# A change to a kernel

A Trainium2 kernel in raw Bass. Each change is traced through the code before it is run; then its result is given, and at the end why.

## The inputs

From the reference program:

~~~python
D_MODEL = 1024
BATCH = 1
SEQ = 512
DEPTH = 1
HEAD_DIM = 64
NSA_HEADS = 8
NSA_GROUPS = 2
NSA_REP = NSA_HEADS // NSA_GROUPS
CMP_BLOCK = 32
CMP_STRIDE = 16
CMP_HIDDEN = 256
SEL_BLOCK = 64
SEL_TOPK = 16
NSA_WINDOW = 512
NSA_QBLOCK = 128
SWA_HEADS = 8
SWA_KV_HEADS = 2
SWA_REP = SWA_HEADS // SWA_KV_HEADS
SWA_WINDOW = 128
SWA_QBLOCK = 128
D_FF = 4 * D_MODEL
NUM_BUCKETS = 32
MAX_DISTANCE = 1024
N_BIAS_HEADS = NSA_HEADS + SWA_HEADS
RMS_EPS = 1e-6
NSA_Q_DIM = NSA_HEADS * HEAD_DIM
NSA_KV_DIM = NSA_GROUPS * HEAD_DIM
SWA_Q_DIM = SWA_HEADS * HEAD_DIM
SWA_KV_DIM = SWA_KV_HEADS * HEAD_DIM
IN_SIZES = (NSA_Q_DIM,) + (NSA_KV_DIM,) * 6 + (3 * NSA_HEADS, SWA_Q_DIM, SWA_KV_DIM, SWA_KV_DIM, D_MODEL, D_MODEL)
IN_DIM = int(sum(IN_SIZES))
IN_OFFSETS = tuple(int(o) for o in np.cumsum(IN_SIZES)[:-1])
DEPTH_2 = 2
GRID_W = 64
CTX_LEN = 256
A_HEADS = D_MODEL // (2 * HEAD_DIM)
A_WIDTH = A_HEADS * 2 * HEAD_DIM
A_IN_WIDTH = 4 * A_WIDTH
B_KV_HEADS = 4
def setup_inputs(seed=0):
    out = dict(first_inputs(seed))
    for name, value in second_inputs(seed + 1).items():
        if name != "x":
            out[name + "_2"] = value
    return out
def setup_inputs(seed=0):
    import zlib
    import numpy as np
    out = dict(_drawn_inputs(seed))
    spreads = {}
    factors = {'attn_sinks': 8.0,
     'b_mod_2': 7.546,
     'norm_g_2': 7.92,
     'a_lambda_q1_2': 8.0,
     'a_lambda_k1_2': 200.0,
     'a_lambda_q2_2': 3.334,
     'a_lambda_k2_2': 2.982,
     'a_subln_g_2': 8.0,
     'b_sink_2': 8.0,
     'final_g_2': 20.784}
    for name, (base, spread) in spreads.items():
        noise = np.random.default_rng([zlib.crc32(name.encode()), seed]).standard_normal(out[name].shape)
        drawn = base * np.exp(spread * noise) if base else spread * noise
        out[name] = jnp.asarray(drawn.astype(out[name].dtype))
    for name, factor in factors.items():
        out[name] = (out[name] * factor).astype(out[name].dtype)
    return out
~~~

## The kernel

This version passes the check below. Parts that the changes do not touch are left out, as marked.

~~~python
from contextlib import ExitStack
import concourse.bass as bass
from concourse import mybir
F32 = mybir.dt.float32
F32R = mybir.dt.float32r
ALU = mybir.AluOpType
ACT = mybir.ActivationFunctionType
AX = mybir.AxisListType
P = 128
D = 1024
KT = D // P
S = 512
C = 256
SC = S + C
QT = S // P
HD = 64
REP = 4
NCMP = 31
# ... lines 19 to 26 left out
SPL = 2
# ... lines 28 to 33 left out
N_UP = 8
N_OUT = 8
N_MLP = 64
N_MOD = 48
N_A = 32
# ... lines 39 to 41 left out
U_UP = U_G + N_G
U_OUT = U_UP + N_UP
U_MLP = U_OUT + N_OUT
U_A = U_MLP + N_MLP
U_AO = U_A + N_A
U_AO_LAST = U_AO + N_OUT
# ... lines 48 to 50 left out
ATT_ORDER = [0, 1, 10, 11, 12, 2, 13, 3, 14, 4, 15, 5, 16, 6, 17, 7, 18, 8, 23, 9, 24, 19, 20, 21, 22]
U_TURN = 22
# ... lines 53 to 59 stand in the diff
SQ_ADDED = 5
SHUFFLE = [(i + 16) % 32 for i in range(32)]
def build(nc, t, out):
    base = 16512
    KB = 1024
    with ExitStack() as ctx:
        def at(name, kb, shape, dt=F32):
            return nc.alloc_sbuf_tensor_at(name, shape, dt, offset=base + int(kb * KB))
        def sem(name):
            return ctx.enter_context(nc.semaphore(name))
        raw = at("raw", 0, [P, RAW, KT, P])
        w_h = at("w_h", 16, [P, SPL, KT, P], F32R)
# ... lines 72 to 81 stand in the diff
        rstd = at("rstd", c0 + 4.5, [P, SC])
        sq = at("sq", c0 + 7.5, [P, 2, SC])
        sqsum = at("sqsum", c0 + 13.5, [P, SC])
        z = c0 + 16.5
        o_ = [0]
        def sm(n):
            a = small[:, o_[0]:o_[0] + n]
            o_[0] += n
            return a
        gains = sm(56).rearrange("p (g k) -> p g k", g=7)
        bmod = sm(48)
        mod = sm(96).rearrange("p (c v) -> p c v", v=2)
# ... lines 94 to 100 left out
        subs = sm(1)
        eps_t = sm(1)
        seps_t = sm(1)
        negm = sm(8)
        sums = sm(8)
        rs = sm(8)
# ... lines 107 to 112 stand in the diff
        dev = sm(7)
        rcol = sm(6)
        varc = sm(4)
        epsc = sm(4)
        mulx = sm(32).rearrange("p (l v k) -> p l v k", l=2, v=2)
# ... lines 118 to 158 left out
        f_t = at("f_t", z + 32, [P, KT, S])
# ... lines 160 to 164 left out
        crow = at("crow", z + 56, [P, 2, D])
        ctanh = at("ctanh", z + 48, [P, 2, D])
# ... lines 167 to 172 stand in the diff
        a_k = at("a_k", z + 51, [P, SC])
        a_qh = at("a_qh", z + 24, [P, SC], F32R)
# ... lines 175 to 177 left out
        a_g = [at("a_g0", z + 54, [P, SC]), at("a_g1", z + 30, [P, SC])]
        ao_t = at("ao_t", z + 48, [P, 2, SC])
        a_vT = at("a_vT", z + 33, [P, SC])
# ... lines 181 to 191 left out
        a_pt2 = at("a_pt2", c0 + 7.5, [P, 2, C])
        a_v = at("a_v", c0 + 13.5, [P, 6, P])
        b_q = at("b_q", z, [P, 8, S])
        b_k = at("b_k", z + 16, [P, 2, SC])
        b_qh = at("b_qh", z, [P, 8, S], F32R)
# ... lines 197 to 203 stand in the diff
        bm0 = at("bm0", z + 44, [P, 512])
        bm1 = at("bm1", z + 46, [P, 640])
# ... lines 206 to 212 left out
        ps = ctx.enter_context(nc.psum_tensor("ps", [P, 8, 512], F32))
        cps = ps[:, 4:8].rearrange("p (v b) c -> p v (b c)", v=2)
        def pair(n):
            return ps[:, 2 * n:2 * n + 2].rearrange("p b c -> p (b c)")
# ... lines 217 to 223 left out
        unit = sem("unit")
# ... lines 225 to 239 left out
        v_self = sem("v_self")
# ... lines 241 to 249 left out
        def done(ins):
            Own.n += 1
            ins.then_inc(v_self, 1)
        def settle(v):
            v.wait_ge(v_self, Own.n)
# ... lines 255 to 260 stand in the diff
            n = u % SPL_ATT
            return (w_h[:, n], w_l[:, n]) if n < 2 else (w_h2[:, n - 2], w_l2[:, n - 2])
        def split_high(act, u, i=None, step=0):
            if u >= U_END and i is None:
                return
            v = lambda c: c if i is None else i * step + c
            assert step % RAW == 0
            act.wait_ge(raw_in[u % RAW], 16 * (u // RAW + 1) if i is None else i * (16 * step // RAW) + 16 * (u // RAW + 1))
            if u < N_ATT + 1:
                if u >= SPL_ATT:
                    act.wait_ge(unit, u - SPL_ATT + 1)
            elif i is None and U_OUT + 4 <= u <= U_MLP + 2:
# ... lines 273 to 278 stand in the diff
        def load_unit(sp, u, src, i=None, step=0):
            if u >= RAW:
                sp.wait_ge(w_lo, u - RAW + 1 if i is None else i * step + (u - RAW + 1))
                if u - RAW < N_SHARED:
                    sp.wait_ge(w_lo2, u - RAW + 1)
            sp.dma_start(raw[:, u % RAW], src).then_inc(raw_in[u % RAW], 16)
        def products(u, parts, k0=0, k1=KT, first=True, last=True, ready=None):
            for k in range(k0, k1):
                if ready:
                    ready(k)
                for wi, w in enumerate(split(u)):
                    for o, xh, xl in parts:
                        mm = nc.tensor.matmul(o, w[:, k], xh(k), start=(first and k == k0 and wi == 0),
                                              stop=(last and k == k1 - 1 and wi == 1))
                    if wi == 0:
                        for o, xh, xl in parts:
                            mm = nc.tensor.matmul(o, w[:, k], xl(k), start=False, stop=False)
            return mm
        def split_ready(pe, u, i=None, step=0):
            pe.wait_ge(w_lo, u + 1 if i is None else i * step + (u + 1))
            if u < N_SHARED:
                pe.wait_ge(w_lo2, u + 1)
        def unit_done(eng, u, i=None, step=0):
            eng.wait_ge(unit, u + 1 if i is None else i * step + (u + 1))
        NORM_SEMS = ["src", "sq", "add", "mm", "ln", "rc", "r", "t", "hi", "lo"]
        class Norm:
            sems = {n: sem("norm_" + n) for n in NORM_SEMS}
            ends = dict.fromkeys(NORM_SEMS, 0)
            def __init__(self, **counts):
                self.base = dict(Norm.ends)
                for n in NORM_SEMS:
                    Norm.ends[n] += counts.get(n, 1 if n in ("mm", "ln", "rc", "r") else 8)
                self.src, self.sq, self.add, self.mm, self.ln, self.rc, self.r, self.t, self.hi, self.lo = \
                    [Norm.sems[n] for n in NORM_SEMS]
            def wait(self, eng, name, count):
                eng.wait_ge(Norm.sems[name], self.base[name] + count)
# ... lines 315 to 325 left out
        def sum_features(pe, nm, n, bank, added=KT):
# ... lines 327 to 331 left out
        def make_rstd(act, nm, n, bank):
            nm.wait(act, "mm", 1)
            src = ps[:, bank:bank + 2].rearrange("p b c -> p (b c)")[:, 0:n]
# ... lines 335 to 337 left out
        def column_sums(src, bank, n, first, last):
            for b in range(n // P):
                mm = nc.tensor.matmul(ps[:, bank, b:b + 1], src[:, b * P:(b + 1) * P], ones[:, 0:1],
                                      start=(first and b == 0), stop=(last and b == n // P - 1))
            return mm
        def root(act, nm, bank, n):
            nm.wait(act, "mm", 1)
            nc.scalar.activation(dev[:, 0:n // P], ps[:, bank, 0:n // P], ACT.Sqrt, bias=eps_t[:], scale=1.0 / D).then_inc(nm.ln, 1)
        def invert(v, nm, n):
            nm.wait(v, "ln", 1)
            nc.vector.reciprocal(rcol[:, 0:n // P], dev[:, 0:n // P]).then_inc(nm.rc, 1)
        def spread(bank, b0, b1):
            for b in range(b0, b1):
                mm = nc.tensor.matmul(ps[:, bank, (b - b0) * P:(b - b0 + 1) * P], rcol[:, b:b + 1].to_broadcast([P, P]), ident[:],
                                      start=True, stop=True)
            return mm
        none = dict(src=0, t=0, hi=0, lo=0)
        nm1 = Norm(src=0, t=0, rc=0)
        nm2a = Norm(**none, sq=0, add=KT + 1)
# ... lines 357 to 368 stand in the diff
        cvec = sem("cvec")
# ... lines 370 to 394 left out
        ml_f = sem("ml_f")
# ... lines 396 to 398 left out
        c_tanh = sem("c_tanh")
# ... lines 400 to 406 stand in the diff
                eng.wait_ge(ha[name], i * (2 * per) + (c * per + k))
            elif c * per + k > 0:
                eng.wait_ge(ha[name], c * per + k)
# ... lines 410 to 433 left out
        def attn_scores(pe, A, n, heads=range(REP)):
# ... lines 435 to 437 left out
            for r in heads[::2]:
# ... lines 439 to 442 left out
                last = len(st["forms"]) - 1
# ... lines 444 to 642 left out
        def steps1():
            out = []
            for i in range(QT):
# ... lines 646 to 667 left out
                for rp in range(2):
                    out.append(dict(q=lambda j, qs=qs, rp=rp: q_s[halves(j % 2), 2 * rp + j // 2, qs],
# ... lines 670 to 674 left out
                                    first=True, end=True, last=(rp == 1), dst=(o1h[:, REP:8, qs], o1l[:, REP:8, qs]), gate=None,
                                    sink=lambda x, rp=rp: by_head(x[:, 0:8])[:, 2 * rp:2 * rp + 2, :], clamp=False))
            return out
        def steps2():
            out = []
            for kt in range(2):
                for i in range(QT):
                    qs = slice(i * P, (i + 1) * P)
                    lo, hi = max(i - 1, 0), min(i + 2, QT)
# ... lines 684 to 686 left out
                    for rp in range(2):
                        keys = lambda b, h, kt, lo, hi: [(C, b[halves(h), kt, S:SC]), (S, b[halves(h), kt, lo * P:hi * P])]
                        out.append(dict(q=lambda j, qs=qs, kt=kt, rp=rp: b_qh[halves(j % 2), kt * REP + 2 * rp + j // 2, qs],
# ... lines 690 to 698 left out
                                        first=True, end=True, last=(rp == 1),
                                        dst=(x1h[:, ts, qs], x1l[:, ts, qs], b_g[:, ts, qs], o_view(ot[:, :])), gate=None,
# ... lines 701 to 708 left out
        def gate_tiles(pe, x):
            for y in (2 * x, 2 * x + 1):
# ... lines 711 to 716 left out
                mm = products(u, [(ps[:, 5], lambda k: x1h[:, k, :], lambda k: x1l[:, k, :])], k, k + 1,
                              first=(k == 0), last=(k == KT - 1))
# ... lines 719 to 819 left out
        def _(g):
            def low(u, i=None, step=4):
                g.wait_ge(w_hi, u + 1 if i is None else i * step + (u + 1))
                ks = slice(0, half) if u < N_SHARED else slice(0, KT)
                h, l = split(u)
                nc.gpsimd.tensor_tensor(l[:, ks], raw[:, u % RAW, ks], h[:, ks].bitcast(F32),
                                        ALU.subtract).then_inc(w_lo, 1)
            for u in range(U_G + 2):
                low(u)
            for j in range(N_G):
                g.wait_ge(g_copy, j + 1)
                nc.gpsimd.tensor_tensor(g_stage[:, j % 3, :], g_stage[:, j % 3, :], rstd[:, 0:S], ALU.mult).then_inc(g_norm, 1)
                low(U_G + j + 2)
            def lows(u0, u1):
                head = (u1 - u0) % 4
                for u in range(u0, u0 + head):
                    low(u)
                with g.Fori(0, (u1 - u0 - head) // 4) as i:
                    for j in range(4):
                        low(u0 + head + j, i)
            for u in range(U_UP + 2, U_MLP):
                low(u)
            with g.Fori(0, 4) as i:
                for j in range(16):
                    low(U_MLP + j, i, 16)
            lows(U_A, U_AO + 1)
            g.wait_ge(ha["lo"], KT - 2)
            low(U_AO + 1)
            for j in range(N_OUT):
                g.wait_ge(ao_ev, j + 1)
                nc.gpsimd.tensor_tensor(hc[:, j, :], hc[:, j, :], ao_t[:, j % 2, :], ALU.add).then_inc(ao_add, 1)
                if j < N_OUT - 1:
                    low(U_AO + j + 2)
            def add_squares(nm, n, a, b):
                for m in range(1, n):
                    nm.wait(g, "sq", m + 1)
                    if m == 1:
                        nc.gpsimd.tensor_tensor(sqsum[:, a:b], sq[:, 0, a:b], sq[:, 1, a:b], ALU.add).then_inc(nm.add, 1)
                    else:
                        nm.wait(g, "add", m - 1)
                        nc.gpsimd.tensor_tensor(sqsum[:, a:b], sqsum[:, a:b], sq[:, m % 2, a:b], ALU.add).then_inc(nm.add, 1)
# ... lines 861 to 871 left out
        def _(pe):
# ... lines 873 to 891 left out
            for u in range(N_ATT):
                src = ATT_ORDER[u]
                split_ready(pe, u)
                if not IS_CMP[u]:
# ... lines 896 to 898 left out
                    if u == 0:
                        for k in range(KT):
                            nm1.wait(pe, "lo", k + 1)
                            mm = products(u, [(ps[:, 0], lambda k: x1h[:, k, :], lambda k: x1l[:, k, :])], k, k + 1,
                                          first=(k == 0), last=(k == KT - 1))
# ... lines 904 to 1003 left out
            column_sums(sumh, 6, S, True, True).then_inc(nm2b.mm, 1)
            mlp(3, range(3, 5))
            nm3c.wait(pe, "add", KT)
            column_sums(sqsum[:, S:SC], 4, C, True, True).then_inc(nm3c.mm, 1)
            mlp(3, range(5, 8))
# ... lines 1009 to 1051 stand in the diff
                    j, k = divmod(x, KT)
# ... lines 1053 to 1065 stand in the diff
            def out_parts(b):
                return [(ps[:, 2 * b], lambda k: x2h[:, k, 0:S], lambda k: x2l[:, k, 0:S]),
                        (ps[:, 2 * b + 1, 0:C], lambda k: x2h[:, k, S:SC], lambda k: x2l[:, k, S:SC])]
# ... lines 1069 to 1107 left out
            def attend(head, more):
                i, c = head
                pos = [0]
                def dense(n):
                    if more:
                        project((i, c + 1), pos[0], n)
                    else:
                        partial_out(pos[0], n)
                    pos[0] += n
# ... lines 1117 to 1129 left out
                def turns(qt):
# ... lines 1131 to 1134 left out
                        wait_head(pe, "te", head, 6, qt)
                    for b in range(6 if qt < QT else 2):
# ... lines 1137 to 1159 stand in the diff
                    mm = nc.tensor.matmul(ps[:, 6], a_v[:, b, :], a_pt[:, b, :], start=(b == 0), stop=(b == 5))
                if not more:
                    dense(3)
                turns(5)
                if more:
# ... lines 1165 to 1170 left out
                wait_head(pe, "sl", head, 1, 1)
                for x, part in enumerate((a_sqh, a_sql)):
                    nc.tensor.matmul(ps[:, 4], ones_r[:], part[:, 0:S], start=(x == 0), stop=(x == 1))
                    mm = nc.tensor.matmul(ps[:, 5, 0:C], ones_r[:], part[:, S:SC], start=(x == 0), stop=(x == 1))
                mm.then_inc(ha["st"], 1)
# ... lines 1176 to 1182 stand in the diff
            last_out()
            end_phase(pe, "ao")
            begin_after(pe, "ao")
            def b_parts(u):
                parts = [(ps[:, gate_bank(u)], lambda k: x2h[:, k, 0:S], lambda k: x2l[:, k, 0:S])]
# ... lines 1188 to 1190 left out
            staggered(pe, U_B, lambda k: nm4.wait(pe, "lo", k + 1), b_parts)
# ... lines 1192 to 1240 left out
        def _(act):
# ... lines 1242 to 1257 left out
            for u in range(N_ATT):
# ... lines 1259 to 1265 left out
                if u in (0, 1):
                    act.wait_ge(raw_ev, u + 1)
                    for g in range(2):
                        for op in range(2):
                            src = vT[g * HD:(g + 1) * HD, u].rearrange("p (t o) -> p t o", o=2)[:, :, op]
# ... lines 1271 to 1321 left out
            def shift_tile(k, l, buf, w):
                a, b = ((0, S), (S, SC))[w]
                return nc.scalar.activation(x2h[:, k, a:b], buf[:, k % 2, a:b], ACT.Identity, bias=mod[:, l * 24 + k, w:w + 1])
            def mlp(i, first, last):
                for j in range(16):
# ... lines 1327 to 1352 left out
                    elif j < 4:
                        for c in (2 * j, 2 * j + 1):
                            if c >= 2:
                                nm3c.wait(act, "add", c - 1)
                            nc.scalar.activation(sq[:, c % 2, S:SC], hc[:, c, S:SC], ACT.Square).then_inc(nm3c.sq, 1)
# ... lines 1358 to 1360 left out
            act.wait_ge(ctx_in, 16)
# ... lines 1362 to 1389 stand in the diff
                    nc.scalar.activation(a_k[:], src, ACT.Copy).then_inc(ha["k"], 1)
                elif j == 2:
# ... lines 1392 to 1403 stand in the diff
                    act.wait_ge(ao_add, j - 1)
                gcol = mod[:, 16 + j, :]
                for w, a, b in ((0, 0, S), (1, S, SC)):
                    ins = nc.scalar.activation(ao_t[:, j % 2, a:b], pair(0)[:, a:b], ACT.Copy, scale=gcol[:, w:w + 1])
# ... lines 1408 to 1411 left out
            def output_rstd(head):
                wait_head(act, "st", head, 1, 1)
                nc.scalar.activation(rstd[:], pair(2)[:, 0:SC], ACT.Ln, bias=seps_t[:], scale=1.0 / P).then_inc(ha["ln"], 1)
                wait_head(act, "ln", head, 1, 1)
                nc.scalar.activation(rstd[:], rstd[:], ACT.Exp, scale=-0.5).then_inc(ha["r"], 1)
            def attend(head, more):
# ... lines 1418 to 1425 left out
                def turned(qt):
                    wait_head(act, "t", head, 6, qt + 1)
                    if qt < QT:
                        nc.scalar.activation(a_pt[:, :, qt * P:(qt + 1) * P],
                                             pair(2)[:, 0:SC].rearrange("p (b q) -> p b q", b=6), ACT.Copy).then_inc(ha["te"], 1)
                    else:
                        nc.scalar.activation(a_pt2[:, :, (qt - QT) * P:(qt - QT + 1) * P],
                                             pair(2)[:, 0:C].rearrange("p (b q) -> p b q", b=2), ACT.Copy).then_inc(ha["te"], 1)
# ... lines 1434 to 1439 stand in the diff
                exps(0, 1)
                if not more:
                    high(KT - 2)
                wait_head(act, "vt", head, 1, 1)
# ... lines 1444 to 1452 stand in the diff
                        exps(qt + 2, 0)
                        if qt == 2 and more:
                            take((i, c + 1), 1, True)
                        exps(qt + 2, 1)
                    if qt == 5 and more:
# ... lines 1458 to 1465 left out
                nc.scalar.activation(a_sq[:], pair(3)[:, 0:SC], ACT.Square).then_inc(ha["sq"], 1)
                if more:
# ... lines 1468 to 1475 stand in the diff
            take_out(7)
            end_phase(act, "heads")
            for m in range(N_OUT):
# ... lines 1479 to 1481 left out
                nc.scalar.activation(sq4[m], hc[:, m, 0:S], ACT.Square).then_inc(nm4.sq, 1)
# ... lines 1483 to 1541 left out
        def _(v):
# ... lines 1543 to 1591 left out
            for u in range(N_ATT):
# ... lines 1593 to 1601 left out
                if u in (0, 1):
# ... lines 1603 to 1605 left out
                    for g in range(2):
                        for op in range(2):
                            v.wait_ge(f_hi, 6 * u + 4)
                            src = vT[g * HD:(g + 1) * HD, u].rearrange("p (t o) -> p t o", o=2)[:, :, op]
# ... lines 1610 to 1675 left out
            for m in range(N_UP):
# ... lines 1677 to 1682 left out
                for h in range(2):
                    ins = nc.vector.scalar_tensor_tensor(out=tg[m][:, h, :], in0=tg[m][:, h, :], scalar=1.0,
# ... lines 1685 to 1712 left out
            scaled = []
# ... lines 1714 to 1749 left out
            def mlp(i, first, last):
                for j in range(16):
# ... lines 1752 to 1758 left out
                    if last and j == 7:
                        invert(v, nm3c, C)
                    if last and k >= 0:
                        if k == 0:
# ... lines 1763 to 1768 stand in the diff
                    unit_done(v, U_MLP + j, i, 16)
                    if j < 8:
# ... lines 1771 to 1774 left out
                        nc.vector.tensor_tensor(m_l[:, j, :], msq[:, j % 2, :], m_h[:, j, :].bitcast(F32),
                                                ALU.subtract).then_inc(ml_lo, 1)
                        v.wait_ge(ml_lo, i * 8 + (j + 1))
                        nc.vector.memset(esk[:, 0:1], 0.0).then_inc(ml_f, 1)
# ... lines 1779 to 1798 left out
                    if not last:
# ... lines 1800 to 1802 left out
                        for w in range(2):
                            v.wait_ge(mod_mul, i * 32 + (2 * c + w + 2))
                            nc.vector.memset(tick[:, w:w + 1], 0.0)
                            nc.vector.tensor_tensor_reduce(
                                out=terms[:], in0=mraw[:, c % MRAW].rearrange("p k m -> p (k m)"), in1=cps[:, w, :],
                                scale=0.5, scalar=0.0, op0=ALU.mult, op1=ALU.add,
# ... lines 1809 to 1830 left out
                                           op1=ALU.add).then_inc(varf_ok, 1)
# ... lines 1832 to 1846 stand in the diff
                    for w in ws:
                        ins = low_tile(k, l, buf, w)
                    ins.then_inc(nm.lo, 1)
                nm.wait(v, "r", 1)
                for k in range(KT):
                    if k >= 2:
                        nm.wait(v, "lo", k - 1)
                    for w in ws:
                        ins = x_tile(k, l, buf, w)
                    ins.then_inc(nm.t, 1)
# ... lines 1857 to 1864 stand in the diff
                wait_head(v, ready, head, 1, 1)
                if head[1] and n == 0:
                    wait_head(v, "t", (head[0], head[1] - 1), 6, 4)
                wait_head(v, "ro", head, 2, n)
# ... lines 1869 to 1877 left out
                nc.vector.tensor_tensor(l[:], x[:], h[:].bitcast(F32), ALU.subtract).then_inc(ha["ro"], 1)
            def gate_up(head):
                g = a_g[head[1] % 2]
                wait_head(v, "gt", head, 1, 1)
                nc.vector.scalar_tensor_tensor(out=g[:], in0=g[:], scalar=1.0, in1=pair(0)[:, 0:SC], op0=ALU.add,
                                               op1=ALU.mult).then_inc(ha["g"], 1)
            def gated(head):
# ... lines 1885 to 1887 left out
                nc.vector.tensor_tensor(g[:], g[:], pair(3)[:, 0:SC], ALU.mult).then_inc(ha["on"], 1)
                wait_head(v, "ro", (head[0], min(head[1] + 1, 7)), 2, 2)
                nc.vector.tensor_copy(a_sqh[:], a_sq[:]).then_inc(ha["sh"], 1)
                wait_head(v, "sh", head, 1, 1)
                nc.vector.tensor_tensor(a_sql[:], a_sq[:], a_sqh[:].bitcast(F32), ALU.subtract).then_inc(ha["sl"], 1)
            def output(head):
                i, c = head
                wait_head(v, "r", head, 1, 1)
                wait_head(v, "on", head, 1, 1)
                dst = o2[:, c, :] if i is None else o2[:, bass.ds(i * 2 + c, 1), :].rearrange("p a s -> p (a s)")
                nc.vector.scalar_tensor_tensor(out=dst, in0=a_g[c % 2][:], scalar=subs, in1=rstd[:], op0=ALU.mult,
# ... lines 1899 to 1911 stand in the diff
                    n = SC if qt < QT else C
# ... lines 1913 to 1951 left out
                if more:
                    rotate((i, c + 1), 0, "q")
                    rotate((i, c + 1), 1, "k")
                gated(head)
# ... lines 1956 to 1964 stand in the diff
            end_phase(v, "heads")
# ... lines 1966 to 1990 left out
            for u in range(N_B - 3):
# ... lines 1992 to 1999 left out
                if u < 10:
                    x = ps[:, gate_bank(u)]
                    scale = -0.125 if u < 8 else 1.0
# ... lines 2003 to 2087 left out
def kernel(x, norm_mix_pre, norm_mix_post, norm_mlp_pre, norm_mlp_post, w_in, cmp_pos_k, cmp_w1_k, cmp_w2_k, cmp_pos_v,
# ... lines 2089 to 2129 left out
    gains = np.stack([np.asarray(norm_mix_pre)[0], np.asarray(norm_mix_post)[0], np.asarray(norm_mlp_pre)[0],
# ... lines 2131 to 2153 left out
~~~

## The check

Each version is built for the chip and then run in the instruction-level simulator with its race detector on. The run must end, and the outputs must be finite and agree with the reference within bounds. A version can fail by a data race, a semaphore race, a deadlock, NaN or inf, wrong values, a read of memory that it has not written, or a refusal by the build. The simulator fills memory that was never written with NaN and refuses most reads of bytes that still belong to an earlier tile.

## Change 1, to the kernel above

~~~diff
--- before.py
+++ after.py
@@ -53,7 +53,7 @@
 U_CPRE = [ATT_ORDER.index(5) + 1, ATT_ORDER.index(9) + 1]
 IS_CMP = [2 <= s < 10 for s in ATT_ORDER]
 PLAIN = [sum(not c for c in IS_CMP[:u]) for u in range(N_ATT + 1)]
-THIRD = {U_OUT + 4: 2, U_OUT + 5: (U_OUT + 2) % SPL, U_OUT + 6: (U_OUT + 3) % SPL, U_OUT + 7: 2, U_MLP + 2: 2}
+THIRD = {U_OUT + 4: 2, U_OUT + 5: (U_OUT + 2) % SPL, U_OUT + 6: (U_OUT + 3) % SPL, U_OUT + 7: 2, U_MLP + 2: 2, U_A + 2: 3}
 G_MIX_PRE, G_MIX_POST, G_MLP_PRE, G_MLP_POST, G_A, G_B, G_FINAL = range(7)
 LAG = 6
 FIN = 6
@@ -72,10 +72,11 @@
         w_l = at("w_l", 24, [P, SPL, KT, P], F32R)
         x1h = at("x1h", 32, [P, KT, S], F32R)
         x1l = at("x1l", 48, [P, KT, S], F32R)
-        x2h = at("x2h", 32, [P, KT, SC], F32R)
-        x2l = at("x2l", 56, [P, KT, SC], F32R)
-        hc = at("hc", 80, [P, KT, SC])
-        c0 = 104
+        SCX = SC + 4
+        x2h = at("x2h", 32, [P, KT, SCX], F32R)
+        x2l = at("x2l", 56.125, [P, KT, SCX], F32R)
+        hc = at("hc", 80.25, [P, KT, SC])
+        c0 = 104.25
         ident = at("ident", c0, [P, P])
         ones = at("ones", c0 + 0.5, [P, P])
         small = at("small", c0 + 1, [P, 896])
@@ -107,6 +108,7 @@
         wgt = sm(8)
         esk = sm(8)
         spare = sm(1)
+        shifted = sm(4)
         mcol = sm(32).rearrange("p (c v) -> p c v", v=2)
         zero = sm(1)
         tick = sm(3)
@@ -167,6 +169,10 @@
         terms = at("terms", z + 64, [P, D])
         xn2 = at("xn2", z + 64, [P, 2, SC])
         xn3 = at("xn3", z + 70, [P, 2, SC])
+        xph = at("xph", z, [P, KT, S], F32R)
+        xpl = at("xpl", z + 70, [P, KT, S], F32R)
+        w_h4 = at("w_h4", z + 16, [P, KT, P], F32R)
+        w_l4 = at("w_l4", z + 20, [P, KT, P], F32R)
         sumh = at("sumh", z + 68, [P, S])
         o2 = at("o2", z, [P, KT, SC])
         a_q = at("a_q", z + 48, [P, SC])
@@ -197,7 +203,7 @@
         b_kh = at("b_kh", z + 16, [P, 2, SC], F32R)
         b_kl = at("b_kl", c0 + 7.5, [P, 2, SC], F32R)
         b_ql = [at(f"b_ql{n}", o, [P, 2, C], F32R)[:] for n, o in enumerate((z + 82.5, z + 84.5, c0 + 4.5, c0 + 13.5))]
-        hcr = at("hcr", 80, [P, KT, SC], F32R)
+        hcr = at("hcr", 80.25, [P, KT, SC], F32R)
         b_ql += [hcr[:, 2 * n:2 * n + 2, S:SC] for n in range(4)]
         b_v = at("b_v", z + 22, [P, 6, 256])
         b_g = at("b_g", z + 28, [P, 8, S])
@@ -255,6 +261,8 @@
         def split(u):
             if THIRD.get(u) == 2:
                 return w_h3[:], w_l3[:]
+            if THIRD.get(u) == 3:
+                return w_h4[:], w_l4[:]
             if u >= N_ATT:
                 n = THIRD.get(u, u % SPL)
                 return w_h[:, n], w_l[:, n]
@@ -273,6 +281,8 @@
                 act.wait_ge(unit, u - 2)
                 if u == U_OUT + 4:
                     act.wait_ge(up_free, 4)
+            elif i is None and u == U_A + 2:
+                act.wait_ge(unit, U_A)
             else:
                 act.wait_ge(unit, v(u - SPL + 1))
             nc.scalar.activation(split(u)[0], raw[:, u % RAW], ACT.Copy).then_inc(w_hi, 1)
@@ -357,12 +367,14 @@
         nm2b = Norm(t=0, ln=0, rc=0, r=0)
         nm3c = Norm(src=0)
         nm3a = Norm(**none, add=KT - 1)
+        nm3p = Norm(src=0, sq=0, add=0, mm=0, ln=0, rc=0, r=0, t=0)
         nm3b = Norm(add=0, mm=0)
         nm4 = Norm(src=0, add=SQ_ADDED - 1)
         nm4c = Norm(src=0, add=KT - 1)
         nm5 = Norm(src=0, add=KT - 1, r=2, t=FIN, hi=0, lo=0)
         sq4 = [sq[:, m % 2, 0:S] for m in range(SQ_ADDED + 1)] + [sqx[:], rstd[:, 0:S]]
         n3_sum = sem("n3_sum")
+        n3_r = sem("n3_r")
         fin_g = sem("fin_g")
         fin_r = sem("fin_r")
         fin_t = sem("fin_t")
@@ -400,7 +412,7 @@
         mod_ev = sem("mod_ev")
         ha = {n: sem("ha_" + n) for n in
               ["q", "k", "v", "g", "gt", "rope", "ro", "vt", "ve", "s", "m", "e", "a", "t", "te", "pv", "sq", "st",
-               "ln", "r", "o", "hi", "lo", "w", "c", "on", "sh", "sl", "ones"]}
+               "ln", "r", "o", "hi", "lo", "w", "c", "on", "sh", "sl", "ones", "em"]}
         def wait_head(eng, name, head, per, k):
             i, c = head
             if i is not None:
@@ -1009,43 +1021,47 @@
             nm3c.wait(pe, "rc", 1)
             spread(5, 0, 2).then_inc(nm3c.r, 1)
             mlp(3, range(8, 16))
+            def first_ctx(j, bank, k0, k1):
+                split_ready(pe, U_A + j)
+                return products(U_A + j, [(ps[:, bank, 0:C + 2], lambda k: x2h[:, k, S:SC + 2], lambda k: x2l[:, k, S:SC + 2])],
+                                k0, k1, first=(k0 == 0), last=(k1 == KT),
+                                ready=(lambda k: nm3c.wait(pe, "lo", k + 1)) if j == 0 else None)
+            def first_x(j, bank, k0, k1):
+                split_ready(pe, U_A + j)
+                return products(U_A + j, [(ps[:, bank], lambda k: xph[:, k, :], lambda k: xpl[:, k, :])], k0, k1,
+                                first=(k0 == 0), last=(k1 == KT))
+            def tile_sum(k):
+                nm3b.wait(pe, "sq", k + 1)
+                column_sums(sq[:, k % 2], 6, S, k == 0, k == KT - 1).then_inc(n3_sum, 1)
             nm3a.wait(pe, "add", KT - 1)
             column_sums(sqsum, 4, S, True, False)
+            pe.wait_ge(ml_f, 4 + N_MLP - 2)
+            first_ctx(0, 1, 0, 2)
             nm3a.wait(pe, "sq", KT)
             column_sums(sq[:, 1], 4, S, False, True).then_inc(nm3a.mm, 1)
+            first_ctx(0, 1, 2, 4)
             nm3a.wait(pe, "rc", 1)
             nm3c.wait(pe, "lo", KT)
             spread(5, 0, 4).then_inc(nm3a.r, 1)
-            def first_ctx(j, k0, k1):
-                split_ready(pe, U_A + j)
-                return products(U_A + j, [(ps[:, 2 * j + 1, 0:C], lambda k: x2h[:, k, S:SC], lambda k: x2l[:, k, S:SC])],
-                                k0, k1, first=(k0 == 0), last=(k1 == KT))
-            def first_x(j, k):
-                return products(U_A + j, [(ps[:, 2 * j], lambda k: x2h[:, k, 0:S], lambda k: x2l[:, k, 0:S])], k, k + 1,
-                                first=(k == 0), last=(k == KT - 1))
+            first_ctx(0, 1, 4, KT)
             pe.wait_ge(ml_f, 4 + N_MLP)
-            nm3c.wait(pe, "lo", KT)
-            def tile_sum(k):
-                nm3b.wait(pe, "sq", k + 1)
-                column_sums(sq[:, k % 2], 6, S, k == 0, k == KT - 1).then_inc(n3_sum, 1)
-            first_ctx(0, 0, KT)
-            tile_sum(0)
-            first_ctx(1, 0, KT // 2)
-            tile_sum(1)
-            first_ctx(1, KT // 2, KT)
-            for k in range(2, KT):
+            first_ctx(1, 3, 0, KT)
+            for k in range(KT):
                 tile_sum(k)
+                nm3p.wait(pe, "lo", k + 1)
+                for j in range(2):
+                    mm = first_x(j, 2 * j, k, k + 1)
+                    if k == KT - 1:
+                        mm.then_inc(unit, 1)
+            first_x(2, 4, 0, 4)
             nm3b.wait(pe, "rc", 1)
             spread(7, 0, 4).then_inc(nm3b.r, 1)
-            for k in range(KT + LAG):
-                if k < KT:
-                    nm3b.wait(pe, "lo", k + 1)
-                    mm = first_x(0, k)
-                    if k == KT - 1:
-                        mm.then_inc(unit, 1)
-                if k >= LAG:
-                    mm = first_x(1, k - LAG)
-            mm.then_inc(unit, 1)
+            first_x(2, 4, 4, KT)
+            nm3b.wait(pe, "src", KT)
+            first_ctx(2, 5, 0, KT).then_inc(unit, 1)
+            first_ctx(3, 6, 0, KT)
+            wait_head(pe, "k", (None, 0), 1, 1)
+            first_x(3, 2, 0, KT).then_inc(unit, 1)
             def project(head, pos, n):
                 i, c = head
                 for x in range(pos, pos + n):
@@ -1053,13 +1069,14 @@
                     u = U_A + 4 * c + j
                     if k == 0:
                         split_ready(pe, u, i, 8)
-                        if i is not None or c:
+                        if i is None and j == 0:
+                            wait_head(pe, "q", (None, 0), 1, 1)
+                        else:
                             wait_head(pe, "gqkv"[j], head, 1, 1 if j else 0)
-                        elif j == 3:
-                            wait_head(pe, "q", head, 1, 1)
-                    b = 4 if i is None and c == 0 and j == 2 else 0
-                    mm = products(u, [(ps[:, b], lambda k: x2h[:, k, 0:S], lambda k: x2l[:, k, 0:S]),
-                                      (ps[:, b + 1, 0:C], lambda k: x2h[:, k, S:SC], lambda k: x2l[:, k, S:SC])],
+                    if i is None and j == 0:
+                        nm3b.wait(pe, "lo", k + 1)
+                    mm = products(u, [(ps[:, 0], lambda k: x2h[:, k, 0:S], lambda k: x2l[:, k, 0:S]),
+                                      (ps[:, 1, 0:C], lambda k: x2h[:, k, S:SC], lambda k: x2l[:, k, S:SC])],
                                   k, k + 1, first=(k == 0), last=(k == KT - 1))
                     if k == KT - 1:
                         mm.then_inc(unit, 1)
@@ -1137,23 +1154,27 @@
                         mm = nc.tensor.transpose(ps[:, 4 + b // 4, (b % 4) * P:(b % 4 + 1) * P],
                                                  a_p[qt % 3][0][:, b * P:(b + 1) * P], ident[:])
                     mm.then_inc(ha["t"], 1)
+                lead = i is None and c == 0
+                if lead:
+                    dense(9)
+                    wait_head(pe, "g", head, 1, 1)
                 wait_head(pe, "ro", head, 2, 2)
                 scores(0)
-                dense(2 if more else 3)
+                dense(1 if lead else 2 if more else 3)
                 wait_head(pe, "v", head, 1, 1)
                 wait_head(pe, "ln", head, 1, 0)
                 for b in range(6):
                     mm = nc.tensor.transpose(ps[:, 4 + b // 4, (b % 4) * P:(b % 4 + 1) * P], a_vT[:, b * P:(b + 1) * P], ident[:])
                 mm.then_inc(ha["vt"], 1)
                 scores(1)
-                dense(4 if more else 3)
+                dense(2 if lead else 4 if more else 3)
                 for qt in range(4):
                     scores(qt + 2)
-                    dense(2 if more else 4 + (qt == 0))
+                    dense(1 if lead else 2 if more else 4 + (qt == 0))
                     turns(qt)
-                    dense(1 + qt % 2 if more else 3)
+                    dense(1 + qt // 2 if lead else 1 + qt % 2 if more else 3)
                 turns(4)
-                dense(4)
+                dense(2 if lead else 4)
                 wait_head(pe, "m", head, 12, 12)
                 wait_head(pe, "te", head, 6, 4)
                 for b in range(6):
@@ -1176,7 +1197,6 @@
                 if not more:
                     dense(7)
                     assert pos[0] == N_OUT * (KT - 1)
-            project((None, 0), 2 * KT, 2 * KT)
             pe.wait_ge(ha["ones"], 1)
             all_heads(pe, attend)
             end_phase(pe, "heads")
@@ -1362,28 +1382,43 @@
             act.dma_start(cos_t[:], t["cos"]).then_inc(tab_in, 16)
             act.dma_start(sin_t[:], t["sin"]).then_inc(tab_in, 16)
             mlp(3, False, True)
+            split_high(act, U_A + 2)
             for c in range(MRAW - 1):
                 act.wait_ge(mod_in[c], 16 * (N_MOD // MRAW + 1))
             act.wait_ge(varf_ok, 1)
             nc.scalar.activation(dev[:, 0:4], varc, ACT.Sqrt).then_inc(nm3a.ln, 1)
             for k in range(KT):
                 nm3b.wait(act, "src", k + 1)
+                nc.scalar.activation(xph[:, k, :], hc[:, k, 0:S], ACT.Copy, scale=mulx[:, 0, 0, k:k + 1]).then_inc(nm3p.hi, 1)
                 if k >= 2:
                     act.wait_ge(n3_sum, k - 1)
                 nc.scalar.activation(sq[:, k % 2, 0:S], hc[:, k, 0:S], ACT.Square).then_inc(nm3b.sq, 1)
             act.wait_ge(n3_sum, KT)
             nc.scalar.activation(dev[:, 0:4], ps[:, 6, 0:4], ACT.Sqrt, bias=eps_t[:], scale=1.0 / D).then_inc(nm3b.ln, 1)
+            nm3b.wait(act, "r", 1)
+            nc.scalar.activation(rstd[:, 0:S], ps[:, 7], ACT.Copy).then_inc(n3_r, 1)
+            split_high(act, U_A + 3)
+            def take_first(j, dst, scale):
+                wait_head(act, "em", (None, 0), 8, 2 * j + 2)
+                nc.scalar.activation(dst[:, S:SC], ps[:, 2 * j + 1, 0:C], ACT.Copy, scale=scale)
+                return nc.scalar.activation(dst[:, 0:S], ps[:, 2 * j], ACT.Identity, bias=shifted[:, j:j + 1], scale=scale)
+            take_first(0, a_q, -0.125).then_inc(ha["q"], 1)
+            take_first(1, a_k, 1.0).then_inc(ha["k"], 1)
             for k in range(KT):
                 nm3b.wait(act, "t", k + 1)
-                shift_tile(k, 0, xn3, 0).then_inc(nm3b.hi, 1)
+                shift_tile(k, 0, xn2, 0).then_inc(nm3b.hi, 1)
+                if k == 3:
+                    split_high(act, U_A + 4)
             nc.scalar.activation(dev[:, 6:7], eps_t, ACT.Tanh)
+            take_first(2, a_vT, 1.0).then_inc(ha["v"], 1)
+            wait_head(act, "em", (None, 0), 8, 8)
+            nc.scalar.activation(a_g[0][:, S:SC], ps[:, 6, 0:C], ACT.Tanh, scale=0.5)
+            nc.scalar.activation(a_g[0][:, 0:S], ps[:, 2], ACT.Tanh, scale=0.5).then_inc(ha["gt"], 1)
+            split_high(act, U_A + 5)
             def take(head, j, ahead):
                 i, c = head
                 unit_done(act, U_A + 4 * c + j, i, 8)
-                begins = i is None and c == 0
-                src = pair(j if begins and j < 3 else 0)[:, 0:SC]
-                if begins and j < 3:
-                    split_high(act, U_A + j + 2)
+                src = pair(0)[:, 0:SC]
                 if j == 0:
                     nc.scalar.activation(a_q[:], src, ACT.Copy, scale=-0.125).then_inc(ha["q"], 1)
                 elif j == 1:
@@ -1392,12 +1427,12 @@
                     nc.scalar.activation(a_vT[:], src, ACT.Copy).then_inc(ha["v"], 1)
                 else:
                     nc.scalar.activation(a_g[c % 2][:], src, ACT.Tanh, scale=0.5).then_inc(ha["gt"], 1)
-                if ahead and (j == 3 or not begins):
+                if ahead:
                     split_high(act, U_A + 4 * c + j + 2, i, 8)
             def high(k):
                 if k >= KT - 2:
                     act.wait_ge(ha["o"], k + 1)
-                nc.scalar.activation(x2h[:, k, :], o2[:, k, :], ACT.Copy).then_inc(ha["hi"], 1)
+                nc.scalar.activation(x2h[:, k, 0:SC], o2[:, k, :], ACT.Copy).then_inc(ha["hi"], 1)
             def take_out(j):
                 unit_done(act, U_AO + j)
                 if j >= 2:
@@ -1434,6 +1469,10 @@
                 if not more:
                     for k in range(1, KT - 2):
                         high(k)
+                lead = i is None and c == 0
+                if lead:
+                    wait_head(act, "ro", head, 2, 1)
+                    take((None, 1), 0, True)
                 if c:
                     output_rstd((i, c - 1))
                 exps(0, 0)
@@ -1444,9 +1483,9 @@
                 nc.scalar.activation(a_v[:].rearrange("p b e -> p (b e)"), pair(2)[:, 0:SC], ACT.Copy).then_inc(ha["ve"], 1)
                 exps(1, 0)
                 exps(1, 1)
-                if more:
+                if more and not lead:
                     take((i, c + 1), 0, True)
-                else:
+                elif not more:
                     take_out(0)
                 for qt in range(6):
                     if qt < 4:
@@ -1468,8 +1507,6 @@
                     take((i, c + 1), 3, True)
                 else:
                     take_out(6)
-            for j in range(4):
-                take((None, 0), j, True)
             all_heads(act, attend)
             output_rstd((None, 7))
             high(KT - 1)
@@ -1763,6 +1800,11 @@
                             for c in range(MRAW - 1):
                                 v.wait_ge(mod_in[c], 16 * (N_MOD // MRAW + 1))
                             nm3c.wait(v, "r", 1)
+                            done(nc.vector.tensor_copy(x2h[:, :, SC:SC + 2], mod[:, 0:KT, :]))
+                            settle(v)
+                            done(nc.vector.tensor_tensor(x2l[:, :, SC:SC + 2], mod[:, 0:KT, :],
+                                                         x2h[:, :, SC:SC + 2].bitcast(F32), ALU.subtract))
+                            settle(v)
                         x_tile(k, 0, xn3, 1).then_inc(nm3c.t, 1)
                         nm3c.wait(v, "hi", k + 1)
                         low_tile(k, 0, xn3, 1).then_inc(nm3c.lo, 1)
@@ -1832,15 +1874,28 @@
             invert(v, nm3a, S)
             nm3a.wait(v, "r", 1)
             scaled = []
-            for k in range(KT + 1):
-                if k < KT:
-                    done(nc.vector.scalar_tensor_tensor(out=f_t[:, k, :], in0=f_t[:, k, :],
-                                                        scalar=gains[:, G_MLP_POST, k:k + 1], in1=ps[:, 5],
-                                                        op0=ALU.mult, op1=ALU.mult))
-                    scaled.append(Own.n)
-                if k:
-                    v.wait_ge(v_self, scaled[k - 1])
-                    nc.vector.tensor_tensor(hc[:, k - 1, 0:S], hc[:, k - 1, 0:S], f_t[:, k - 1, :], ALU.add).then_inc(nm3b.src, 1)
+            def g_scale(k):
+                done(nc.vector.scalar_tensor_tensor(out=f_t[:, k, :], in0=f_t[:, k, :],
+                                                    scalar=gains[:, G_MLP_POST, k:k + 1], in1=ps[:, 5],
+                                                    op0=ALU.mult, op1=ALU.mult))
+                scaled.append(Own.n)
+            def g_add(k):
+                v.wait_ge(v_self, scaled[k])
+                nc.vector.tensor_tensor(hc[:, k, 0:S], hc[:, k, 0:S], f_t[:, k, :], ALU.add).then_inc(nm3b.src, 1)
+            def g_low(k):
+                nm3p.wait(v, "hi", k + 1)
+                nc.vector.scalar_tensor_tensor(out=xpl[:, k, :], in0=hc[:, k, 0:S], scalar=mulx[:, 0, 0, k:k + 1],
+                                               in1=xph[:, k, :].bitcast(F32), op0=ALU.mult, op1=ALU.subtract).then_inc(nm3p.lo, 1)
+            g_scale(0)
+            g_add(0)
+            g_scale(1)
+            for k in range(KT):
+                if 1 <= k < KT - 1:
+                    g_scale(k + 1)
+                    g_add(k + 1)
+                g_low(k)
+                if k == 0:
+                    g_add(1)
             def modulated(nm, l, buf, ws):
                 def low(k):
                     nm.wait(v, "hi", k + 1)
@@ -1857,8 +1912,22 @@
                     if k:
                         low(k - 1)
                 low(KT - 1)
+            def evict_first(j, bank, ctx_bank, scale):
+                unit_done(v, U_A + j)
+                nc.vector.tensor_scalar(shifted[:, j:j + 1], ps[:, ctx_bank, C:C + 1], scale, None, ALU.mult).then_inc(ha["em"], 1)
+                nc.vector.tensor_tensor(ps[:, bank], ps[:, bank], rstd[:, 0:S], ALU.mult).then_inc(ha["em"], 1)
             invert(v, nm3b, S)
-            modulated(nm3b, 0, xn3, (0,))
+            v.wait_ge(n3_r, 1)
+            evict_first(0, 0, 1, -0.125)
+            evict_first(1, 2, 3, 1.0)
+            modulated(nm3b, 0, xn2, (0,))
+            evict_first(2, 4, 5, 1.0)
+            unit_done(v, U_A + 3)
+            done(nc.vector.tensor_copy(shifted[:, 3:4], ps[:, 6, C:C + 1]))
+            nc.vector.tensor_tensor(ps[:, 2], ps[:, 2], rstd[:, 0:S], ALU.mult).then_inc(ha["em"], 1)
+            settle(v)
+            wait_head(v, "em", (None, 0), 8, 7)
+            nc.vector.tensor_scalar(ps[:, 2], ps[:, 2], shifted[:, 3:4], None, ALU.add).then_inc(ha["em"], 1)
             v.wait_ge(tab_in, 32)
             def rotate(head, n, ready):
                 x, h, l = ((a_q, a_qh, a_ql), (a_k, a_kh, a_kl))[n]
@@ -1899,13 +1968,13 @@
                                                op1=ALU.mult).then_inc(ha["o"], 1)
             def low(k):
                 v.wait_ge(ha["hi"], k)
-                nc.vector.tensor_tensor(x2l[:, k, :], o2[:, k, :], x2h[:, k, :].bitcast(F32), ALU.subtract).then_inc(ha["lo"], 1)
+                nc.vector.tensor_tensor(x2l[:, k, 0:SC], o2[:, k, :], x2h[:, k, 0:SC].bitcast(F32), ALU.subtract).then_inc(ha["lo"], 1)
             def high_low(k):
                 if k == 0:
                     unit_done(v, U_AO - 1)
-                done(nc.vector.tensor_copy(x2h[:, k, :], o2[:, k, :]))
+                done(nc.vector.tensor_copy(x2h[:, k, 0:SC], o2[:, k, :]))
                 settle(v)
-                nc.vector.tensor_tensor(x2l[:, k, :], o2[:, k, :], x2h[:, k, :].bitcast(F32), ALU.subtract).then_inc(ha["lo"], 1)
+                nc.vector.tensor_tensor(x2l[:, k, 0:SC], o2[:, k, :], x2h[:, k, 0:SC].bitcast(F32), ALU.subtract).then_inc(ha["lo"], 1)
             def attend(head, more):
                 i, c = head
                 def mins(qt):
@@ -1956,9 +2025,14 @@
                 if more:
                     gate_up((i, c + 1))
             rotate((None, 0), 0, "q")
+            wait_head(v, "gt", (None, 0), 1, 1)
+            done(nc.vector.scalar_tensor_tensor(out=a_g[0][:, S:SC], in0=a_g[0][:, S:SC], scalar=1.0, in1=ps[:, 6, 0:C],
+                                                op0=ALU.add, op1=ALU.mult))
+            nc.vector.scalar_tensor_tensor(out=a_g[0][:, 0:S], in0=a_g[0][:, 0:S], scalar=1.0, in1=ps[:, 2], op0=ALU.add,
+                                           op1=ALU.mult).then_inc(ha["g"], 1)
+            settle(v)
             rotate((None, 0), 1, "k")
             nc.vector.tensor_copy(ones_r[:], ones[:]).then_inc(ha["ones"], 1)
-            gate_up((None, 0))
             all_heads(v, attend)
             output((None, 7))
             low(KT - 1)
~~~

### Trace

1. Hunks in order:
- `THIRD` gains `U_A + 2: 3`.
- x2h and x2l grow to `SCX`=772 columns. x2l, hc, hcr and c0 move by 0.125 or 0.25 KiB.
- `shifted` takes 4 small columns.
- xph (z..z+16), xpl (z+70..z+86), w_h4 (z+16..z+20) and w_l4 (z+20..z+24) are new.
- `split` returns w_h4/w_l4 for code 3. `split_high` waits `unit, U_A` for U_A+2.
- New `nm3p`, `n3_r` and `ha["em"]`.
- PE start of the A phase: `first_ctx`, `first_x`, banks 0 to 7. `project` gets new waits and only banks 0/1. The `lead` dense counts are new, and the initial `project` is gone.
- ACT: xph, rstd copy, `take_first`, tanh of bank 6/2, and reordered takes.
- Vector: shift columns into x2h/x2l, `g_scale/g_add/g_low`, `evict_first`, the gate and narrowed `[.., 0:SC]`.
- The GpSimd block has no hunk.

2. Space. x2h is 8*772*4 = 24704 bytes = 24.125 KiB, so 32 to 56.125. x2l ends at 80.25 and hc ends at 104.25. z = 104.25+16.5 = 120.75. The highest printed end is b_ql at z+84.5+2 = 207.25 KiB = 212224 bytes. Adding 16512 gives 228736, below 224 KiB = 229376. xpl ends at z+86, lower still. This fits.

3. Shift columns. `x2h[:, :, SC:SC + 2]` is written from `mod[:, 0:KT, :]` on Vector before the first `nm3c.t`. PE reads them in `first_ctx` after `nm3c.wait(pe, "lo", k + 1)`, and that increment follows both `settle(v)` calls. The rhs has C+2 = 258 columns, and x's shift (v=0) falls in PSUM column C, which is what `shifted` reads. Sums agree: (hc*mulx) times W, multiplied by rstd, plus W times shift.

4. PSUM banks at the start.
- Bank 5 holds the nm3a spread that `g_scale` reads. `first_ctx(2, 5)` follows `nm3b.wait(pe, "src", KT)`, after the last g_scale.
- Bank 6 holds tile sums read by ACT. PE has waited for `nm3b` rc, which follows ln, so `first_ctx(3, 6)` is ordered.
- Bank 2 is reused by `first_x(3, 2)` after ha k = 1, when `take_first(1)` has read banks 3 and 2.
- Bank 0 is reused by project for head 1 after q = 1.

5. `em` counts: evict_first 0, 1, 2 give 2, 4, 6, and the last two instructions give 7 and 8. ACT waits 2, 4, 6, then 8. All increments come from Vector, so no other engine can meet a wait.

6. Unit counts: both j=0 and j=1 increment at k=7, giving U_A+2. `first_ctx(2)` gives U_A+3 after first_x(2), and first_x(3) gives U_A+4. ACT splits U_A+3 at unit ≥ U_A+2, U_A+4 at U_A+3, and U_A+5 at U_A+4. Each split precedes its PE use and follows the slot's last reader. No cycle shows.

7. Dense counts for lead: 9+1+2, then 1,1,1,1 and 1,1,2,2, then 2, giving 24. The ordinary path is 2+4+8+(1+2+1+2)+4 = 24. Both agree before turns(5). `dense(9)` reaches j=1 of head 1, which needs q of head 1. ACT supplies it through `take((None, 1), 0, True)`, which needs ro ≥ 1 and unit ≥ U_A+5, from the first eight tiles of `dense(9)`, and this does not depend on PE's later work.

8. Overlaps. xpl covers xn3 (z+70..z+76). Its context readers are ACT (`nm3c` hi, waited by Vector) and Vector itself, both earlier. The x modulation moves to xn2, outside xpl. xph overlaps o2; o2[0] is written by the first `output`, after all first units. Some other names at z..z+24 are left out, so nothing is claimed on them.

9. Does every engine name the same buffer for every A unit? ACT and PE call `split(u)` with u = U_A+4c+j(+2). Only the explicit `split_high(act, U_A + 2)` and `first_x/first_ctx(2)` hit the new entry. In loops, c+1 ≥ 1 for project (u ≥ U_A+4), and split-ahead starts at U_A+6. So ACT puts unit U_A+6's high part in `w_h[:, (U_A+6)%2]`, and PE reads that slot of w_h and w_l.

10. GpSimd runs `lows(U_A, U_AO + 1)`. U_AO = U_A + N_A = U_A+32, so u1-u0 = 33 and head = 1. `low(U_A)` is straight code. Then comes `Fori(0, 8)` with `low(u0 + head + j, i)`, a body emitted once with static u = U_A+1, U_A+2, U_A+3, U_A+4. In `low`, the register i enters only `g.wait_ge(w_hi, ... i * step + (u + 1))`; `split(u)` is resolved when the body is built.
- i=0, j=1: unit U_A+2, split gives w_h4/w_l4. Correct.
- i=1, j=1: unit U_A+6. The instruction is still `w_l4 = raw[(U_A+2)%RAW] - w_h4`, with w_h4 holding U_A+2's weights. ACT wrote w_h slot (U_A+6)%2. w_l of that slot is not written.
- i=4: unit U_A+18, likewise. i=7: unit U_A+30, likewise.

11. Is the MLP case the same thing, with U_MLP+2 in THIRD inside a loop? There the GpSimd step is 16 with j from 0 to 15, and PE and ACT also name mlp units statically with step 16, so all engines agree on w_l3. In the A phase GpSimd's step is 4 while ACT and PE use 8 with c ≥ 1, so they disagree.

12. Effect: w_lo is still incremented, so PE does not stall. For U_A+6 it multiplies by w_h of U_A+6 and by w_l left from U_A+4 (q tile of head 1). The same holds for U_A+10, 14, ..., 30, the j=2 (value) units of heads 1 to 7. The low parts are finite and belong to other weights. The value projections lose their correction and gain a foreign one, on every schedule.

13. Does the stray access also race? w_l4 is z+20..z+24 and w_h4 z+16..z+20; o2[:,5] is z+15..z+18, o2[:,6] z+18..z+21. The stray write for U_A+30 precedes unit U_A+31 and take of head 7, which precede `output` of head 6, so o2[6] is not damaged. The stray read of w_h4 for U_A+30 starts after ACT's take(head 7, 0) in attend(6), where Vector's output of head 5 writes o2[5]. Vector's position for that call is left out, so a race is possible but not shown. PE's read of w_l4 for U_A+2 ended long before, since w_hi for U_A+6 needs unit U_A+5.

14. Weighing: the PSUM moves, counts and shift algebra hold. The certain fault is GpSimd's loop body still bound to `split(U_A + 2)`, giving foreign low halves in seven value units. How tight the bound is is not printed, but the kernel pays for three products per weight to carry those low halves. The forecast is finite values beyond the bound, with a race over o2[5] as the second possibility.

Verdict before the run: it gives wrong values (chance of passing: 8 in 100).

### Result

The version read memory that it had not written, or went out of bounds.

~~~text
RuntimeError: Attempt to read data for sbuf tensor w_h4_117 (id: 74) accessed memory that's potentially conflicting with
  - o2_120 (line 67, 
~~~

## Trying a fix

Steps 10 and 13 already hold the fault: GpSimd's repeated `split(U_A + 2)` keeps naming `w_h4`. The message's read of w_h4_117 (id: 74) conflicts with o2_120; its text stops after "line 67,". Peeling through `U_A + 4` leaves 28 units, seven full passes without the special entry.

~~~diff
--- before.py
+++ after.py
@@ -855,5 +855,7 @@
                 for j in range(16):
                     low(U_MLP + j, i, 16)
-            lows(U_A, U_AO + 1)
+            for u in range(U_A, U_A + 5):
+                low(u)
+            lows(U_A + 5, U_AO + 1)
             g.wait_ge(ha["lo"], KT - 2)
             low(U_AO + 1)
~~~

The loop body now names `U_A + 5` to `U_A + 8`, whose `w_h`, `w_l` and `raw` slots repeat every four units, so `w_h4` is read only for `U_A + 2`. The count stays 5 + 28 = 33 and the `w_hi` waits continue without a gap. No memory is added. A pass is more likely than not; the main risk is a hidden race in left-out lines, around the moved start of the phase or the names under the new tiles. Chance of passing: 72 in 100.

The patched version passed the check.

The run confirms that keeping `U_A + 2` out of the repeated body ends the refusal and that no further failure follows; it does not show which trip made the read, and the patched version was not run on a chip. The patch cures the fault: GpSimd again writes each later unit's low half where PE reads it. It adds no wait and gives up nothing of the change, only one loop trip for four more straight units.

## Why change 1 failed

A loop body keeps the buffer that `split(u)` returned when the body was built; the register `i` moves only the semaphore wait. Before the change `THIRD` had no entry in the A phase, so `u % SPL` chose the slot, and a step of 4 keeps that choice right on every trip. By the code a chip would be harmed too: seven units' low halves never reach the slots PE reads. The size of that error was not run.

The trace in hindsight. Steps 9 to 11 reached the cause, and step 13 set out the overlap of `w_h4` with `o2[:, 5]`. Step 13 then treated it only as a possible race, because "Vector's position for that call is left out". The given check also refuses most reads of bytes that still belong to an earlier tile, and that outcome was never weighed.

Printed ACT code favours it. In `attend` of head 6, `output_rstd((i, c - 1))` releases head 5's `r` before `take((i, c + 1), 0, True)` issues the split of U_A+30. Vector's `output` of head 5 waits on `r` and `on`, and GpSimd's read waits on that split. The write to `o2[:, 5]` was therefore likely to land first.

Step 14 ranked wrong values first. Values are compared only if the run ends, while the refusal stops it before that.

To carry over. When one unit gets a special buffer through a table looked up at build time, check every engine's register loop that emits that unit in its body. Where the body does name it on later trips, find which unit each trip stands for and which tensor owns the buffer's bytes by then.
